# A change to a kernel

A Trainium2 kernel in Tile. Each change is traced through the code before it is run; then its result is given, and at the end why.

## The inputs

From the reference program:

~~~python
D_MODEL = 1024
BATCH = 1
SEQ = 512
DEPTH = 1
DEC_BATCH = 8
DEC_SEQ = 4
PAST_LEN = 4096
PAGE_SIZE = 128
LRU_WIDTH = D_MODEL // 2
LRU_HEADS = 8
LRU_HEAD_DIM = LRU_WIDTH // LRU_HEADS
LRU_CONV = 4
LRU_C = 8.0
SC_WIDTH = D_MODEL // 2
SC_CONV = 3
SSM_WIDTH = D_MODEL // 2
SSM_GROUP = 16
SSM_GROUPS = SSM_WIDTH // SSM_GROUP
SSM_STATE = 64
N_BRANCH = 3
D_FF = 4 * D_MODEL
N_IN = 2 * LRU_WIDTH + 3 * SC_WIDTH + SSM_WIDTH + N_BRANCH * D_MODEL
SPLITS = [LRU_WIDTH, 2 * LRU_WIDTH, 2 * LRU_WIDTH + SC_WIDTH, 2 * LRU_WIDTH + 2 * SC_WIDTH,
          2 * LRU_WIDTH + 3 * SC_WIDTH, 2 * LRU_WIDTH + 3 * SC_WIDTH + SSM_WIDTH]
ALPHA = (2 * DEPTH) ** 0.25
BETA = (8 * DEPTH) ** -0.25
LN_EPS = 1e-5
kernel_name = "hybrid_rglru_shortconv_s5_step"
F32 = jnp.float32
_first_inputs = setup_inputs
_narrow_inputs = setup_inputs
~~~

The reference program's inputs, by name, type and shape:

~~~text
x_prompt: float32 [1, 512, 1024]
x_sample: float32 [8, 4, 1024]
state_lru_conv: float32 [1, 8, 3, 512]
state_lru_h: float32 [1, 8, 512]
state_sconv: float32 [1, 8, 2, 512]
state_ssm_re: float32 [1, 8, 32, 64]
state_ssm_im: float32 [1, 8, 32, 64]
w_in: float32 [1, 1024, 6144]
conv_a_w: float32 [1, 4, 512]
conv_a_b: float32 [1, 512]
gate_x_w: float32 [1, 8, 64, 64]
gate_x_b: float32 [1, 512]
gate_a_w: float32 [1, 8, 64, 64]
gate_a_b: float32 [1, 512]
lru_lambda: float32 [1, 512]
conv_b_w: float32 [1, 3, 512]
ssm_a_re: float32 [1, 32, 64]
ssm_a_im: float32 [1, 32, 64]
ssm_log_dt: float32 [1, 32, 64]
ssm_b_re: float32 [1, 32, 64, 16]
ssm_b_im: float32 [1, 32, 64, 16]
ssm_c_re: float32 [1, 32, 16, 64]
ssm_c_im: float32 [1, 32, 16, 64]
ssm_d: float32 [1, 512]
glu_w: float32 [1, 512, 512]
glu_b: float32 [1, 512]
proj_a: float32 [1, 512, 1024]
proj_b: float32 [1, 512, 1024]
proj_c: float32 [1, 512, 1024]
w_out: float32 [1, 1024, 1024]
ln1_g: float32 [1, 1024]
ln1_b: float32 [1, 1024]
mlp_up: float32 [1, 1024, 4096]
mlp_down: float32 [1, 4096, 1024]
ln2_g: float32 [1, 1024]
ln2_b: float32 [1, 1024]
~~~

## The kernel

This version passes the check below. Parts that the changes do not touch are left out, as marked.

~~~python
import math
from contextlib import ExitStack
import numpy as np
import concourse.bass as bass
import concourse.tile as tile
from concourse import mybir
from concourse._compat import with_exitstack
from concourse.masks import make_identity
F32 = mybir.dt.float32
F32R = mybir.dt.float32r
I32 = mybir.dt.int32
AF = mybir.ActivationFunctionType
ALU = mybir.AluOpType
MUL, ADD, SUB = ALU.mult, ALU.add, ALU.subtract
D = 1024
NB, NS = 8, 4
TS = NB * NS
TP = 512
T = TS + TP
H2 = T // 2
HA = TS + TP // 2
HB = TP // 2
KT = D // 128
NCH = T // 4
ALPHA = 2.0 ** 0.25
EPS = 1e-5
MAGIC = 12582912.0
DFF = 4096
NG = DFF // 512
RAHEAD = 2
W2 = 1
AH1 = 4
UA = [13, 15, 17, 19, 21, 22, 24, 25]
UB = [a + 1 for a in UA]
UC = [a + (2 if a > 18 else 3) for a in UA]
UP = [max(a - 3, UB[i - 2] if i > 1 else 0) for i, a in enumerate(UA)]
K4_FIRST = {"a": (3,), "c": ()}
CP = {}
_o = 0
for _n, _w in (("caw", 16), ("cab", 4), ("gxb", 4), ("gab", 4), ("lam", 4), ("cbw", 12), ("glb", 4),
               ("l1g", 8), ("l1b", 8), ("slc", 96), ("slh", 32), ("ssc", 64),
               ("are", 16), ("aim", 16), ("ldt", 16), ("d", 16), ("h0r", 128), ("h0i", 128)):
    CP[_n] = (_o, _w)
    _o += _w
NCP = _o
ST = {"lc": 0, "lh": 108, "sc": 144, "sr": 216, "si": 360}
NST = 504
def z_blocks():
    us = [20, 21, 22, 23]
    xy = [b for c in range(4) for b in (c, 4 + c)]
    sb = [8, 9, 10, 11]
    cs = [b for c in range(4) for b in (12 + c, 16 + c)]
    return us, xy, sb, cs
@with_exitstack
def kernel_body(ctx: ExitStack, tc: tile.TileContext, I, O):
    nc = tc.nc
    V, S, G, PE = nc.vector, nc.scalar, nc.gpsimd, nc.tensor
    const = ctx.enter_context(tc.tile_pool(name="const", bufs=1))
    slot = ctx.enter_context(tc.tile_pool(name="slot", bufs=14))
    rawp = ctx.enter_context(tc.tile_pool(name="rawp", bufs=3))
    wp = ctx.enter_context(tc.tile_pool(name="wp", bufs=4))
    tp_ = ctx.enter_context(tc.tile_pool(name="tmp", bufs=4))
    small = ctx.enter_context(tc.tile_pool(name="small", bufs=6))
    psb = ctx.enter_context(tc.tile_pool(name="psb", bufs=4, space=bass.MemoryType.PSUM))
    ph1 = ExitStack()
    s1 = ph1.enter_context(tc.tile_pool(name="s1", bufs=1))
    s2 = ph1.enter_context(tc.tile_pool(name="s2", bufs=2))
    def stile(dt=F32, shape=(128, 4, T), name="s"):
        return slot.tile(list(shape), dt, tag="s", name=name)
    def ttile(n=T, name="t"):
        return tp_.tile([128, n], F32, tag="t", name=name)
    def big():
        return psb.tile([128, 2, 512], F32, tag="big", name="big")
    def flat(ps):
        return ps[:, :, 0:H2]
    def two(ap):
        return ap.rearrange("p (h n) -> p h n", h=2)
    NSUB = I["w"].shape[0]
    wst = {"raw": 0, "sub": 0, "r": {}, "hl": {}, "wp2": None, "cnt": -1, "ahead": 2, "lim": 38}
    def w_load(i):
        r = rawp.tile([128, 1024], F32, tag="raw", name="raw")
        nc.sync.dma_start(out=r, in_=I["w"][i])
        wst["r"][i] = r
    def w_raw(i):
        while wst["raw"] <= min(i + RAHEAD, NSUB - 1):
            w_load(wst["raw"])
            wst["raw"] += 1
    def w_split(i, pool=None):
        w_raw(i)
        r = wst["r"].pop(i)
        h, l = wtile(pool)
        S.copy(h, r)
        V.tensor_tensor(l, r, h.bitcast(F32), op=SUB)
        wst["hl"][i] = (h, l)
    def wtile(pool=None):
        if pool is None:
            pool = wp
            if wst["wp2"] is not None:
                wst["cnt"] += 1
                if wst["cnt"] % (4 + W2) >= 4:
                    pool = wst["wp2"]
        h = pool.tile([128, 1024], F32R, tag="wh", name="wh")
        l = pool.tile([128, 1024], F32R, tag="wl", name="wl")
        return h, l
    def wget(i, ahead=None):
        ahead = wst["ahead"] if ahead is None else ahead
        while wst["sub"] <= min(i + ahead, wst["lim"] - 1):
            w_split(wst["sub"])
            wst["sub"] += 1
        return wst["hl"].pop(i)
    cur = [0]
    def wnext(ahead=None):
        r = wget(cur[0], ahead)
        cur[0] += 1
        return r
    def mm3(pairs, first, last, wh, wl, xh, xl):
        for oi, (w, x) in enumerate(((wh, xh), (wh, xl), (wl, xh))):
            for out, a, b in pairs:
                PE.matmul(out, w, x[:, a:b], start=first and oi == 0, stop=last and oi == 2)
    HALVES = ((0, H2), (H2, T))
    PHALVES = ((0, HA), (HA, T))
    def outs_flat(ps):
        return [(ps[:, h, 0:H2], h * H2, (h + 1) * H2) for h in range(2)]
    def outs_p(ps):
        return [(ps[:, 0, 0:HA], 0, HA), (ps[:, 1, TS:HA], HA, T)]
    warm = const.tile([128, 1], F32, name="warm")
# ... lines 127 to 131 left out
    cp = const.tile([128, NCP], F32, name="cp")
    gw = const.tile([128, 2, 4, 128], F32, name="gw")
    def C(n, a=0, b=None):
        o, w = CP[n]
        return cp[:, o + a:o + (w if b is None else b)]
    st = const.tile([128, NST], F32, name="st")
    st_lc = st[:, 0:108].rearrange("p (c b k) -> p c b k", c=4, b=9)
    st_lh = st[:, 108:144].rearrange("p (c b) -> p c b", c=4)
    st_sc = st[:, 144:216].rearrange("p (c b k) -> p c b k", c=4, b=9)
    st_sr = st[:, 216:360].rearrange("p (j b) -> p j b", j=16)
    st_si = st[:, 360:504].rearrange("p (j b) -> p j b", j=16)
    UW = 384
    wu = {}
    for q in range(4):
        r = rawp.tile([128, 1024], F32, tag="raw", name="raw")
# ... lines 147 to 153 left out
        h = wp.tile([128, 1024], F32R, tag="wh", name="wh")
        l = wp.tile([128, 1024], F32R, tag="wl", name="wl")
# ... lines 156 to 167 left out
    ident = const.tile([128, 128], F32, name="ident")
    make_identity(nc, ident)
    def X(k):
        return xh[k // 4][:, k % 4], xl[k // 4][:, k % 4]
    U = stile(shape=(128, 16, NCH), name="U")
    us_t = stile(shape=(128, 4, 4, NCH), name="us_t")
    def us_evac(ct, ps):
        for h in range(2):
            src = ps[:, h, 0:H2].rearrange("p (n s) -> p s n", s=4)
            dst = us_t[:, ct, :, h * (NCH // 2):(h + 1) * (NCH // 2)]
            (S.copy if h else V.tensor_copy)(dst, src)
    ups = [big() for _ in range(3)]
    for q in range(4):
        h, l = wu[q]
# ... lines 182 to 187 left out
    for ct in range(3):
        us_evac(ct, ups[ct])
    def tt(e, o, a, b, op):
        e.tensor_tensor(o, a, b, op=op)
    def ts(e, o, a, s0, s1_, op0, op1=None):
        if op1 is None:
            e.tensor_scalar(o, a, s0, None, op0=op0)
        else:
            e.tensor_scalar(o, a, s0, s1_, op0=op0, op1=op1)
    def ptile(n, name, dt=F32):
        return const.tile([128, n], dt, name=name)
    scr = {"o": 0}
    def stemp(n):
        o = scr["o"]
        scr["o"] += n
        return scr["t"][:, o:o + n]
    def precise_exp(dst, v, n, name):
        k = stemp(n)
        r = stemp(n)
# ... lines 207 to 219 left out
    P = {}
    def params():
# ... lines 222 to 230 left out
        sp = stemp(4)
# ... lines 232 to 241 left out
        V.scalar_tensor_tensor(sp, sp, 2.0, sq, op0=MUL, op1=ADD)
# ... lines 243 to 267 left out
        for c in (c1, c2v, c3):
            V.scalar_tensor_tensor(angf, kk, -c, angf, op0=MUL, op1=ADD)
        r2 = stemp(128)
        sn = const.tile([128, 8, 16], F32, name="sn")
        cn = const.tile([128, 8, 16], F32, name="cn")
        snf = sn.rearrange("p f j -> p (f j)")
        cnf = cn.rearrange("p f j -> p (f j)")
        tt(V, r2, angf, angf, MUL)
        f = [1.0 / math.factorial(i) for i in range(13)]
        ts(V, snf, r2, f[9], -f[7], MUL, ADD)
        for c in (f[5], -f[3], 1.0):
            tt(V, snf, snf, r2, MUL)
            ts(V, snf, snf, c, None, ADD)
        tt(V, snf, snf, angf, MUL)
        ts(V, cnf, r2, -f[10], f[8], MUL, ADD)
        for c in (-f[6], f[4], -f[2], 1.0):
            tt(V, cnf, cnf, r2, MUL)
# ... lines 285 to 301 left out
        A_r = const.tile([128, 16, 4], F32, name="A_r")
        A_i = const.tile([128, 16, 4], F32, name="A_i")
        F_r = const.tile([128, 16, 4], F32, name="F_r")
        F_i = const.tile([128, 16, 4], F32, name="F_i")
        u1, u2 = stemp(16), stemp(16)
        def cmul(orr, oi, ar, ai, br, bi):
            tt(V, u1, ar, br, MUL)
            tt(V, u2, ai, bi, MUL)
            tt(V, orr, u1, u2, SUB)
            tt(V, u1, ar, bi, MUL)
            tt(V, u2, ai, br, MUL)
            tt(V, oi, u1, u2, ADD)
# ... lines 314 to 338 left out
        P.update(A_r=A_r, A_i=A_i, F_r=F_r, F_i=F_i, rho=rho, cn=cn, sn=sn)
    def etable():
        E_r = stile(shape=(128, 16, 128), name="E_r")
        E_i = stile(shape=(128, 16, 128), name="E_i")
        cn, sn = P["cn"], P["sn"]
        G.memset(E_r[:, :, 0:1], 1.0)
        G.memset(E_i[:, :, 0:1], 0.0)
        et = stile(shape=(128, 2, 16, 64), name="Et")
        t1, t2 = et[:, 0], et[:, 1]
        for m in range(7):
            n = 1 << m
            cb = cn[:, m + 1].unsqueeze(2).to_broadcast([128, 16, n])
            sb_ = sn[:, m + 1].unsqueeze(2).to_broadcast([128, 16, n])
            er, ei = E_r[:, :, 0:n], E_i[:, :, 0:n]
            a, b = t1[:, :, 0:n], t2[:, :, 0:n]
            tt(G, a, er, cb, MUL)
            tt(G, b, ei, sb_, MUL)
            tt(G, E_r[:, :, n:2 * n], a, b, SUB)
            tt(G, a, er, sb_, MUL)
            tt(G, b, ei, cb, MUL)
            tt(G, E_i[:, :, n:2 * n], a, b, ADD)
        P.update(E_r=E_r, E_i=E_i)
    ZC, YT = [], []
    SU = {}
    ssr = const.tile([128, 16, NB], F32, name="ssr")
    ssi = const.tile([128, 16, NB], F32, name="ssi")
    def ssm_pre(u):
        j0 = 2 * u
        bc = s1.tile([128, 2, 4, 32], F32, tag="bc", name="bc", bufs=2)
        nc.sync.dma_start(out=bc, in_=I["bc"][:, j0:j0 + 2])
        wt = s1.tile([128, 2, 2, 4, 32], F32, tag="wt", name="wt")
        oo = s2.tile([128, 2, 2, 4, 32], F32, tag="oo", name="oo")
        t1 = s1.tile([128, 2, 4, 32], F32, tag="xc", name="sp1")
        t2 = s1.tile([128, 2, 4, 32], F32, tag="xd", name="sp2")
        nci = s2.tile([128, 2, 32], F32, tag="nci", name="nci")
        sh = [128, 2, 4, 32]
        def cb(x):
            return x[:, j0:j0 + 2].unsqueeze(3).to_broadcast(sh)
        def bb(i):
            return bc[:, :, i].unsqueeze(2).to_broadcast(sh)
        Fr, Fi, Ar, Ai = cb(P["F_r"]), cb(P["F_i"]), cb(P["A_r"]), cb(P["A_i"])
        ts(G, nci, bc[:, :, 3], -1.0, None, MUL)
        nb = nci.unsqueeze(2).to_broadcast(sh)
        tt(G, t1, Fr, bb(0), MUL)
        tt(G, t2, Fi, bb(1), MUL)
        tt(G, wt[:, 0], t1, t2, SUB)
        tt(G, t1, Fr, bb(1), MUL)
        tt(G, t2, Fi, bb(0), MUL)
        tt(G, wt[:, 1], t1, t2, ADD)
        tt(G, t1, Ar, bb(2), MUL)
        tt(G, t2, Ai, nb, MUL)
        tt(G, oo[:, 0], t1, t2, ADD)
        tt(G, t1, Ar, nb, MUL)
        tt(G, t2, Ai, bb(2), MUL)
        tt(G, oo[:, 1], t1, t2, SUB)
        SU[u] = {"bc": bc, "wt": wt, "oo": oo, "nci": nci}
    def ssm_a(u):
        q = SU[u]
        wt, bc, nci = q["wt"], q["bc"], q["nci"]
        pb = big()
        wps, kps = pb[:, 0], pb[:, 1]
        for r in range(2):
            for j in range(2):
                o = (2 * r + j) * 128
                PE.transpose(wps[:, o:o + 128], wt[:, r, j].rearrange("p s c -> p (s c)"), ident)
        W = s1.tile([128, 2, 2, 128], F32, tag="W", name="W")
        S.copy(W.rearrange("p r j n -> p (r j n)"), wps)
        for j in range(2):
            o = kps[:, 32 * j:32 * j + 32]
            PE.matmul(o, wt[:, 0, j].rearrange("p s c -> p (s c)"), bc[:, j, 2], start=True, stop=False)
            PE.matmul(o, wt[:, 1, j].rearrange("p s c -> p (s c)"), nci[:, j], start=False, stop=True)
        M = s1.tile([128, 2, 128], F32, tag="M", name="M")
        G.memset(M, 0.0)
        n = 0
        for s in range(4):
            for sp in range(s, 4):
                qd = 3 - (sp - s)
                dst = M[32 * s:32 * s + 32, :, 32 * sp:32 * sp + 32]
                src = kps[32 * qd:32 * qd + 32, 0:64].rearrange("p (j c) -> p j c", j=2)
                (S.copy if n % 2 else V.tensor_copy)(dst, src)
                n += 1
        for j in range(2):
            V.scalar_tensor_tensor(M[:, j], ident, C("d", 2 * u + j, 2 * u + j + 1), M[:, j], op0=MUL, op1=ADD)
        q["W"], q["M"] = W, M
    def ssm_b(u):
        q = SU[u]
        W = q["W"]
        j0 = 2 * u
        sps = []
        pb = big()
        for r in range(2):
            b = pb[:, r]
            for j in range(2):
                PE.matmul(b[:, j * NCH:(j + 1) * NCH], W[:, r, j], U[:, j0 + j], start=True, stop=True)
            sps.append(b[:, 0:2 * NCH].rearrange("p (j n) -> p j n", j=2))
        V.tensor_copy(ssr[:, j0:j0 + 2], sps[0][:, :, 0:NB])
        V.tensor_copy(ssi[:, j0:j0 + 2], sps[1][:, :, 0:NB])
        sr, si = sps[0][:, :, NB:], sps[1][:, :, NB:]
        er, ei = P["E_r"][:, j0:j0 + 2], P["E_i"][:, j0:j0 + 2]
        X_ = s1.tile([128, 2, 2, 128], F32, tag="X", name="X")
        a = s1.tile([128, 2, 128], F32, tag="xa", name="xa")
        b = s1.tile([128, 2, 128], F32, tag="xb", name="xb")
        c = s1.tile([128, 2, 128], F32, tag="xc", name="xc")
        d = s1.tile([128, 2, 128], F32, tag="xd", name="xd")
        tt(V, a, sr, er, MUL)
        tt(V, b, si, ei, MUL)
        tt(V, c, si, er, MUL)
        tt(V, d, sr, ei, MUL)
        tt(V, X_[:, 0], a, b, ADD)
        tt(V, X_[:, 1], c, d, SUB)
        for j in range(2):
            rb = P["rho"][:, j0 + j:j0 + j + 1].to_broadcast([128, 128])
            for r in range(2):
                V.tensor_tensor_scan(X_[:, r, j], rb, X_[:, r, j], 0.0, op0=MUL, op1=ADD)
        HP = s2.tile([128, 2, 2, 137], F32, tag="HP", name="HP")
        G.memset(HP[:, :, :, 8:9], 0.0)
        G.tensor_copy(HP[:, 0, :, 0:NB], C("h0r", 8 * j0, 8 * j0 + 16).rearrange("p (j b) -> p j b", j=2))
        G.tensor_copy(HP[:, 1, :, 0:NB], C("h0i", 8 * j0, 8 * j0 + 16).rearrange("p (j b) -> p j b", j=2))
        tt(V, a, er, X_[:, 0], MUL)
        tt(V, b, ei, X_[:, 1], MUL)
        tt(V, c, er, X_[:, 1], MUL)
        tt(V, d, ei, X_[:, 0], MUL)
        tt(G, HP[:, 0, :, 9:137], a, b, SUB)
        tt(G, HP[:, 1, :, 9:137], c, d, ADD)
        S.copy(st_sr[:, j0:j0 + 2, 8:9], HP[:, 0, :, 136:137])
        S.copy(st_si[:, j0:j0 + 2, 8:9], HP[:, 1, :, 136:137])
        q["HP"] = HP
    def ssm_c(u):
        q = SU.pop(u)
        M, oo, HP = q["M"], q["oo"], q["HP"]
        b = big()
        y = b[:, 0, 0:2 * NCH].rearrange("p (j n) -> p j n", j=2)
        for j in range(2):
            PE.matmul(y[:, j], M[:, j], U[:, 2 * u + j], start=True, stop=False)
            PE.matmul(y[:, j], oo[:, 0, j].rearrange("p s c -> p (s c)"), HP[:, 0, j, 0:NCH], start=False, stop=False)
            PE.matmul(y[:, j], oo[:, 1, j].rearrange("p s c -> p (s c)"), HP[:, 1, j, 0:NCH], start=False, stop=True)
        if not YT:
            YT.append(stile(shape=(128, 16, NCH), name="Y"))
        Y = YT[0]
        S.activation(Y[:, 2 * u:2 * u + 2], y, AF.Gelu_apprx_tanh)
    def z_move(jj):
        if not ZC:
            ZC.append(stile(shape=(128, 4, 4, NCH), name="zc"))
        zc = ZC[0]
        for s in range(4):
            nc.sync.dma_start(out=zc[32 * jj:32 * jj + 32, :, s], in_=YT[0][32 * s:32 * s + 32, jj:16:4])
    def ssm_state():
        a4r = P["A_r"][:, :, 3].unsqueeze(2).to_broadcast([128, 16, NB])
        a4i = P["A_i"][:, :, 3].unsqueeze(2).to_broadcast([128, 16, NB])
        h0r = C("h0r").rearrange("p (j b) -> p j b", j=16)
        h0i = C("h0i").rearrange("p (j b) -> p j b", j=16)
        a = s1.tile([128, 16, NB], F32, tag="xa", name="fa")
        b = s1.tile([128, 16, NB], F32, tag="xb", name="fb")
        tt(G, a, a4r, h0r, MUL)
        tt(G, b, a4i, h0i, MUL)
        tt(G, a, a, b, SUB)
        tt(G, st_sr[:, :, 0:NB], a, ssr, ADD)
        tt(G, a, a4r, h0i, MUL)
        tt(G, b, a4i, h0r, MUL)
        tt(G, a, a, b, ADD)
        tt(G, st_si[:, :, 0:NB], a, ssi, ADD)
    def z_tile(outs):
        h, l = wnext()
        for k in range(KT):
            a, b = X(k)
            sl = slice(k * 128, k * 128 + 128)
            mm3(outs, k == 0, k == KT - 1, h[:, sl], l[:, sl], a, b)
# ... lines 506 to 509 left out
    def u_move(jj):
        for sx in range(4):
            nc.sync.dma_start(out=U[32 * sx:32 * sx + 32, jj:16:4], in_=us_t[32 * jj:32 * jj + 32, :, sx])
    SL, SH_, SSC = C("slc"), C("slh"), C("ssc")
    aT = stile(name="aT")
    bx = stile(name="bx")
    gy = stile(name="gy")
    xcs = {}
    def a_conv(ct, ps):
        xp = ttile(571, "xp")
        xs = xp[:, 0:56].rearrange("p (b k) -> p b k", b=NB)
        V.tensor_copy(xs[:, :, 0:3], SL[:, 24 * ct:24 * ct + 24].rearrange("p (b k) -> p b k", b=NB))
        V.memset(xp[:, 56:59], 0.0)
        S.copy(xs[:, :, 3:7], ps[:, 0, 0:TS].rearrange("p (b s) -> p b s", b=NB))
        S.copy(two(xp[:, 59:571]), ps[:, :, TS:HA])
        S.copy(st_lc[:, ct, 0:NB], xs[:, :, 4:7])
        S.copy(st_lc[:, ct, NB], xp[:, 568:571])
        def w(k):
            return C("caw", 4 * k + ct, 4 * k + ct + 1)
        acc = ttile(568, "cacc")
        V.tensor_scalar(acc, xp[:, 0:568], w(0), C("cab", ct, ct + 1), op0=MUL, op1=ADD)
        for k in (1, 2):
            V.scalar_tensor_tensor(acc, xp[:, k:568 + k], w(k), acc, op0=MUL, op1=ADD)
        xc = ttile(T, "xc")
        V.scalar_tensor_tensor(xc[:, 0:TS].rearrange("p (b s) -> p b s", b=NB), xs[:, :, 3:7], w(3),
                               acc[:, 0:56].rearrange("p (b k) -> p b k", b=NB)[:, :, 0:4], op0=MUL, op1=ADD)
        V.scalar_tensor_tensor(xc[:, TS:T], xp[:, 59:571], w(3), acc[:, 56:568], op0=MUL, op1=ADD)
        xcs[ct] = xc
    def a_gate(ct):
        xc = xcs.pop(ct)
        hb, c2 = P["hb"], P["c2"]
        tx = ttile(T, "tx")
        for g in range(2):
# ... lines 543 to 545 left out
            if g == 0:
                S.activation(two(tx), flat(ps), AF.Tanh, bias=hb[:, ct:ct + 1], scale=0.5)
                V.scalar_tensor_tensor(bx[:, ct], tx, 1.0, xc, op0=ADD, op1=MUL)
            else:
                ta = ttile(T, "ta")
                S.activation(two(ta), flat(ps), AF.Tanh, bias=hb[:, 4 + ct:5 + ct], scale=0.5)
                S.activation(aT[:, ct], ta, AF.Tanh, bias=c2[:, ct:ct + 1], scale=c2[:, ct:ct + 1])
    AQ = {}
    def a_sqrt():
        AQ["q"] = stile(name="q")
        S.activation(AQ["q"], aT, AF.Sqrt, scale=-1.0)
    def a_coef(ct):
        r = ttile(T, "r")
        ts(G, r, aT[:, ct], -1.0, 1.0, MUL, ADD)
        V.reciprocal(r, r)
        ts(G, aT[:, ct], r, 2.0, -1.0, MUL, ADD)
        tt(V, r, r, AQ["q"][:, ct], MUL)
        tt(V, bx[:, ct], bx[:, ct], r, MUL)
    def a_scan():
        tm = s1.tile([128, 4, NB], F32, tag="tm", name="tm")
        prev = C("slh").rearrange("p (c b) -> p c b", c=4)
        for s in range(4):
            tt(V, tm, aT[:, :, s:TS:4], prev, MUL)
            prev = bx[:, :, s:TS:4]
            tt(V, prev, tm, prev, ADD)
        S.copy(st_lh[:, :, 0:NB], prev)
        for ct in range(4):
            V.tensor_tensor_scan(bx[:, ct, TS:T], aT[:, ct, TS:T], bx[:, ct, TS:T], 0.0, op0=MUL, op1=ADD)
        S.copy(st_lh[:, :, NB:NB + 1], bx[:, :, T - 1:T])
    def a_out(ct):
        tt(V, gy[:, ct], gy[:, ct], bx[:, ct], MUL)
        if ct == 0:
            AQ["ah"], AQ["al"] = stile(F32R, name="ah"), stile(F32R, name="al")
        S.copy(AQ["ah"][:, ct], gy[:, ct])
        tt(V, AQ["al"][:, ct], gy[:, ct], AQ["ah"][:, ct].bitcast(F32), SUB)
    side = {}
    def at(i, f, *a):
        side.setdefault(i, []).append((f, a))
    def run_side(i):
        for f, a in side.pop(i, []):
            f(*a)
    for u in range(8):
        at(UP[u], ssm_pre, u)
        at(UA[u], ssm_a, u)
        at(UB[u], ssm_b, u)
        at(UC[u], ssm_c, u)
    for jj in range(4):
        at(1 + jj, u_move, jj)
        at(30 + jj, z_move, jj)
    for ct in range(4):
        at(2 * ct + 2, a_gate, ct)
        at(9 + ct, a_coef, ct)
        at(14 + ct, a_out, ct)
    at(2, etable)
    side[9].insert(0, (a_sqrt, ()))
    at(13, a_scan)
    at(UB[7], ssm_state)
    at(UC[7], lambda: x_load())
    ti = 0
    for ct in range(4):
        ps = big()
# ... lines 607 to 613 left out
        run_side(ti)
        ti += 1
    sbt = stile(name="sbt")
    for ct in range(4):
        ps = big()
        z_tile(outs_flat(ps))
        S.copy(two(sbt[:, ct]), flat(ps))
        run_side(ti)
        ti += 1
    bh, bl = stile(F32R, name="bh"), stile(F32R, name="bl")
    for ct in range(4):
        ps = big()
        z_tile(outs_p(ps))
        sc = ttile(T, "sc")
        S.copy(sc[:, 0:TS], ps[:, 0, 0:TS])
        S.copy(two(sc[:, TS:T]), ps[:, :, TS:HA])
        run_side(ti)
        ti += 1
        ps = big()
        z_tile(outs_p(ps))
        up = ttile(562, "up")
        us_ = up[:, 0:48].rearrange("p (b k) -> p b k", b=NB)
        V.tensor_copy(us_[:, :, 0:2], SSC[:, 16 * ct:16 * ct + 16].rearrange("p (b k) -> p b k", b=NB))
        V.memset(up[:, 48:50], 0.0)
        tt(V, us_[:, :, 2:6], ps[:, 0, 0:TS].rearrange("p (b s) -> p b s", b=NB),
           sc[:, 0:TS].rearrange("p (b s) -> p b s", b=NB), MUL)
        tt(V, two(up[:, 50:562]), ps[:, :, TS:HA], two(sc[:, TS:T]), MUL)
        S.copy(st_sc[:, ct, 0:NB], us_[:, :, 4:6])
        S.copy(st_sc[:, ct, NB], up[:, 560:562])
        def w(k):
            return C("cbw", 4 * k + ct, 4 * k + ct + 1)
        acc = ttile(560, "bacc")
        V.tensor_scalar(acc, up[:, 0:560], w(0), None, op0=MUL)
        V.scalar_tensor_tensor(acc, up[:, 1:561], w(1), acc, op0=MUL, op1=ADD)
        vv = ttile(T, "vv")
        V.scalar_tensor_tensor(vv[:, 0:TS].rearrange("p (b s) -> p b s", b=NB), us_[:, :, 2:6], w(2),
                               acc[:, 0:48].rearrange("p (b k) -> p b k", b=NB)[:, :, 0:4], op0=MUL, op1=ADD)
        V.scalar_tensor_tensor(vv[:, TS:T], up[:, 50:562], w(2), acc[:, 48:560], op0=MUL, op1=ADD)
        tt(V, vv, vv, sbt[:, ct], MUL)
        S.copy(bh[:, ct], vv)
        tt(V, bl[:, ct], vv, bh[:, ct].bitcast(F32), SUB)
        run_side(ti)
        ti += 1
    N1, N2 = slice(0, H2), slice(H2, T)
    X0 = [[t[i] for t in (xh, xl)] for i in range(2)]
    xq = []
    def x_load():
        for i in range(2):
            xq.append(stile(name="xq"))
            nc.sync.dma_start(out=xq[i], in_=I["xT"][:, 4 * i:4 * i + 4])
    def t_put(t):
        d = stile(F32R, shape=(128, 2, 4, H2), name="Tt")
        S.copy(d[:, 0], t)
        V.tensor_tensor(d[:, 1], t, d[:, 0].bitcast(F32), op=SUB)
        return d
    def t_sum(i):
        a, b = xq
        d, e = ((a, N1), (a, N2), (b, N2), (b, N1))[i], ((a, N2), (b, N2), (b, N2), (b, N1))[i]
        f = (d, d, (a, N1), (b, N2))[i]
        d, e, f = (x[:, :, n] for x, n in (d, e, f))
        tt(V, d, e, f, SUB)
    def t_puts():
        a, b = xq
        return [t_put(x[:, :, n]) for x, n in ((a, N1), (b, N2), (a, N2), (b, N1))]
    def t_make(x):
        sr = srp.tile([128, 2, 4, H2], F32, tag="sr", name="sr")
        u, v = sr[:, 0], sr[:, 1]
        tt(V, u, x[0][:, :, N2], x[0][:, :, N1], SUB)
        r = [t_put(u)]
        tt(V, v, x[1][:, :, N2], u, SUB)
        r.append(t_put(v))
        tt(V, u, x[1][:, :, N2], x[0][:, :, N2], SUB)
        r.append(t_put(u))
        tt(V, v, x[1][:, :, N1], v, SUB)
        r.append(t_put(v))
        return r
    wq = {"prep": [], "n": 0, "live": 0, "t": [], "cap": 4 + W2, "pool": {}, "free": []}
    def pump():
        while wq["live"] < wq["cap"] and wq["n"] < len(wq["prep"]):
            wq["t"].append(wq["prep"][wq["n"]]())
            wq["n"] += 1
            wq["live"] += 1
        if wq["n"] == len(wq["prep"]):
            while wq["live"] < wq["cap"] and wst["sub"] < wst["lim"]:
                w_split(wst["sub"], wq["free"].pop(0))
                wst["sub"] += 1
                wq["live"] += 1
    def take():
        pump()
        return wq["t"].pop(0)
    def done(W):
        wq["live"] -= 1
        wq["free"].append(wq["pool"].pop(id(W[0])))
        pump()
    def raw(i, j):
        w_raw(j)
        return wst["r"][i]
    def split(src, n=1024):
        pool = wq["free"].pop(0)
        h, l = wtile(pool)
        wq["pool"][id(h)] = pool
        S.copy(h[:, 0:n], src)
        V.tensor_tensor(l[:, 0:n], src, h[:, 0:n].bitcast(F32), op=SUB)
        return h, l
    def ready(i):
        W = wst["hl"].pop(i)
        wq["pool"][id(W[0])] = wq["free"].pop(-1)
        return W
    def add_plain(i):
        wq["prep"].append(lambda: ready(i) if i in wst["hl"] else split(raw(i, i)))
    def add_pair(i):
        sd = {}
        def p_s():
            a, b = raw(i, i), raw(i + 1, i)
            sr = srp.tile([128, 2048], F32, tag="sr", name="sr")
            A11, A12, A21, A22 = a[:, 0:512], a[:, 512:], b[:, 0:512], b[:, 512:]
            S1, S2, S3, S4 = (sr[:, 512 * q:512 * q + 512] for q in range(4))
            tt(G, S1, A21, A22, ADD)
            tt(G, S2, S1, A11, SUB)
            tt(G, S3, A11, A21, SUB)
            tt(G, S4, A12, S2, SUB)
            sd["s"] = sr
            return split(sr[:, 0:1024])
        wq["prep"] += [lambda: split(raw(i, i)), p_s, lambda: split(sd["s"][:, 1024:]),
                       lambda: split(raw(i + 1, i)[:, 512:], 512)]
    def prod(out, W, o, x):
        h, l = W
        for k in range(4):
            sl = slice(o + 128 * k, o + 128 * k + 128)
            for oi, (w, y) in enumerate(((h, x[0]), (h, x[1]), (l, x[0]))):
                PE.matmul(out, w[:, sl], y[:, k], start=k == 0 and oi == 0, stop=k == 3 and oi == 2)
    def pair7(X, Tt):
        t = [ttile(T, "rl") for _ in range(2)]
        uu = upp.tile([128, 4, H2], F32, tag="uu", name="uu")
        p1, u2, u3, u4 = (uu[:, i] for i in range(4))
        def Tx(i):
            return [Tt[i][:, 0], Tt[i][:, 1]]
        def mk():
            return big()[:, 0, 0:H2]
# ... lines 753 to 783 left out
    def k4(ps_outs, W, c, kh, kl):
        h, l = W
        for k in range(4):
            sl = slice(k * 256 + c * 128, k * 256 + c * 128 + 128)
            mm3(ps_outs, k == 0, k == 3, h[:, sl], l[:, sl], kh[:, k], kl[:, k])
    def merge_b(kh, kl):
        nonlocal ti
        W = None
        for mt in range(8):
            g = big()
            z_tile(outs_flat(g))
            if mt % 2 == 0:
                W = wnext()
            p = big()
            k4(outs_flat(p), W, mt % 2, kh, kl)
            th = ttile(T, "th")
            S.activation(two(th), flat(g), AF.Tanh, scale=0.5)
            V.scalar_tensor_tensor(two(M_(mt)), two(th), 1.0, flat(p), op0=ADD, op1=MUL)
            run_side(ti)
            ti += 1
    def merge7(kh, kl, k4f, pl, out=None):
        nonlocal ti
        def prj():
            W = take()
            r = []
            for e in range(2):
                r.append(big())
                k4(outs_flat(r[e]), W, e, kh, kl)
            done(W)
            return r
        for q in range(4):
# ... lines 815 to 817 left out
            elif q in pl:
                ps, t, g = [], [ttile(T, "t") for _ in range(2)], []
                for e in range(2):
                    g.append(big())
                    W = take()
# ... lines 823 to 845 left out
    def M_(mt):
        return m[mt // 4][:, mt % 4]
    merge_b(bh, bl)
    ph1.close()
    srp = ctx.enter_context(tc.tile_pool(name="srp", bufs=1))
    upp = ctx.enter_context(tc.tile_pool(name="upp", bufs=1))
    wst["wp2"] = ctx.enter_context(tc.tile_pool(name="wp2", bufs=W2))
# ... lines 853 to 887 left out
    for ct in range(4):
# ... lines 889 to 891 left out
    W = None
    for ct in range(4):
        if ct % 2 == 0:
            W = take()
# ... lines 896 to 902 left out
        S.activation(two(th), flat(ps), AF.Tanh, bias=P["hb"][:, 8 + ct:9 + ct], scale=0.5)
        V.scalar_tensor_tensor(th, th, 1.0, zt, op0=ADD, op1=MUL)
# ... lines 905 to 907 left out
        V.scalar_tensor_tensor(dv, tv, 0.5, cv.bitcast(F32), op0=MUL, op1=SUB)
# ... lines 909 to 918 left out
    def pair_ap(t, mp, a, b):
        return t[mp // 2][:, 2 * (mp % 2):2 * (mp % 2) + 2, a:b]
    TOK = ((0, 32), (32, 160), (160, 288), (288, 416), (416, 544))
    L = {}
    epst = const.tile([128, 1], F32, name="epst")
    V.memset(epst, EPS)
    l1g = const.tile([128, 8], F32, name="l1g")
    ts(V, l1g, C("l1g"), -0.5, None, MUL)
    def ln_T(t):
        c0, c1 = TOK[t]
        n = c1 - c0
        tp = big()
        for ft in range(8):
            o = 128 * (ft % 4)
            PE.transpose(tp[0:n, ft // 4, o:o + 128], x1[ft // 4][:, ft % 4, c0:c1], ident)
        bs = small.tile([128, 2, 6], F32, tag="bs", name="bs")
        for h in range(2):
            V.bn_stats(bs[0:n, h], tp[0:n, h])
        L[t] = [n, tp, bs]
    def ln_rstd(n, bs):
        mv = small.tile([128, 2], F32, tag="mv", name="mv")
        V.bn_aggr(mv[0:n], bs[0:n])
        rs = small.tile([128, 4], F32, tag="rs", name="rs")
        v, y, q, nm = (rs[0:n, i:i + 1] for i in range(4))
        mu = mv[0:n, 0:1]
        S.activation(y, mv[0:n, 1:2], AF.Sqrt, bias=epst[0:n])
        ts(V, v, mv[0:n, 1:2], EPS, None, ADD)
        V.reciprocal(y, y)
        V.scalar_tensor_tensor(q, y, v, y, op0=MUL, op1=MUL)
        V.scalar_tensor_tensor(y, q, 3.0, y, op0=SUB, op1=MUL)
        return mu, y, nm
    def ln1_N(t):
        n, tp, bs = L[t]
        mu, y, nm = ln_rstd(n, bs)
        V.scalar_tensor_tensor(nm, mu, -1.0, y, op0=MUL, op1=MUL)
        xn = stile(shape=(128, 2, 512), name="xn")
        S.activation(xn[0:n], tp[0:n], AF.Identity, bias=nm, scale=y)
        L[t] = [n, xn]
    def ln1_B(t):
# ... lines 958 to 970 left out
        for a in range(2):
            S.copy(x1h[a][:, :, c0:c1], x1[a][:, :, c0:c1])
            tt(G, x1l[a][:, :, c0:c1], x1[a][:, :, c0:c1], x1h[a][:, :, c0:c1].bitcast(F32), SUB)
    def kmm(outs, W, nk, kw, c, xs, k0, K):
        h, l = W
        for k in range(nk):
            sl = slice(k * kw + c, k * kw + c + 128)
            kk = k0 + k
            mm3(outs, kk == 0, kk == K - 1, h[:, sl], l[:, sl], xs[0][kk // 4][:, kk % 4], xs[1][kk // 4][:, kk % 4])
    def tokmm(out, W, xs, k0, K, c0, first):
        h, l = W
        for k in range(2):
            kk = k0 + k
            xa, xb = (x[kk // 4][:, kk % 4, c0:c0 + 128] for x in xs)
            sl = slice(512 * k, 512 * k + 512)
            for oi, (x, w) in enumerate(((xa, h), (xa, l), (xb, h))):
                PE.matmul(out, x, w[:, sl], start=first and kk == 0 and oi == 0, stop=kk == K - 1 and oi == 2)
    def wo_A():
        for mp in range(4):
            ps = big()
            for e in range(2):
                kmm([(ps[:, e, 0:HA], 0, HA)], wnext(), KT, 128, 0, (mh, ml), 0, KT)
            r = pair_ap(x1, mp, 0, HA)
            V.scalar_tensor_tensor(r, r, ALPHA, ps[:, :, 0:HA], op0=MUL, op1=ADD)
    bsB = [small.tile([128, 2, 6], F32, tag="bs", name="bs") for _ in range(2)]
    wob = {}
    def wo_B(i):
# ... lines 998 to 1000 left out
        W = wnext()
# ... lines 1002 to 1046 left out
    def up_pair(g, q):
        if g not in fs:
            fs[g] = ([stile(F32R, name="fh")], [stile(F32R, name="fl")])
        fh, fl = fs[g][0][0], fs[g][1][0]
        t = pair7(X1, Tt1)
        for e in range(2):
            f, v = 2 * q + e, t[e]
            S.activation(v, v, AF.Relu)
            S.activation(v, v, AF.Square)
            S.copy(fh[:, f], v)
            tt(V, fl[:, f], v, fh[:, f].bitcast(F32), SUB)
    def down_mp(g, mp, W):
        for e in range(2):
            ps = big()
            kmm(outs_flat(ps), W, 4, 256, 128 * e, fs[g], 0, 4)
            dst = two(x1[mp // 2][:, 2 * (mp % 2) + e])
            V.scalar_tensor_tensor(dst, dst, ALPHA if g == 0 else 1.0, flat(ps), op0=MUL, op1=ADD)
# ... lines 1064 to 1072 left out
    for g in range(2, NG):
        for q in range(2):
            for mp in (2 * q, 2 * q + 1):
                W = take()
# ... lines 1077 to 1081 left out
    def downh(Ws, g, a, b, ln=()):
        n = b - a
        for mp in range(4):
            ps = big()
            for e in range(2):
                kmm([(ps[:, e, 0:n], a, b)], Ws[mp], 4, 256, 128 * e, fs[g], 0, 4)
            r = pair_ap(x1, mp, a, b)
            V.tensor_tensor(r, r, ps[:, :, 0:n], op=ADD)
            if mp < len(ln):
                ln_T(ln[mp])
                ln2_N(ln[mp])
# ... lines 1093 to 1112 left out
    def wslot():
        i = cur[0]
        cur[0] += 1
        assert wst["sub"] == i
        w_raw(i)
        wst["sub"] += 1
        r = wst["r"].pop(i)
        t = stile(F32R, shape=(128, 2, 1024), name="w7")
        S.copy(t[:, 0], r)
        V.tensor_tensor(t[:, 1], r, t[:, 0].bitcast(F32), op=SUB)
        return t[:, 0], t[:, 1]
    def toklast(out, c, c0):
        for e in range(2):
            h, l = W7[2 * c + e]
            for k in range(4):
                xa, xb = (x[0][:, k, c0:c0 + 128] for x in fs[g7])
                sl = slice(256 * k, 256 * k + 256)
                for oi, (x, w) in enumerate(((xa, h), (xa, l), (xb, h))):
                    PE.matmul(out[:, 256 * e:256 * e + 256], x, w[:, sl], start=False, stop=e == 1 and k == 3 and oi == 2)
# ... lines 1132 to 1142 left out
    for t in (3, 4):
        c0, c1 = TOK[t]
        ps = [big() for _ in range(2)]
        bs = small.tile([128, 2, 6], F32, tag="bs", name="bs")
# ... lines 1147 to 1153 left out
def _layout(i):
    f = np.float32
    def A(n):
        return np.asarray(i[n], dtype=f)
# ... lines 1158 to 1160 left out
    def k8(w, cols):
        return w[:, cols].reshape(8, 128, -1).transpose(1, 0, 2).reshape(128, -1)
    def blk(w, b):
        return k8(w, slice(128 * b, 128 * b + 128))
    def k4(w, c):
        return w[:, 256 * c:256 * c + 256].reshape(4, 128, 256).transpose(1, 0, 2).reshape(128, 1024)
    us, xy, sb, cs = z_blocks()
# ... lines 1168 to 1170 left out
        subs.append(np.concatenate([u3[q], np.zeros((128, 256), f)], axis=1))
# ... lines 1172 to 1175 left out
    def merge(base, p, k4f=None):
        for q in range(4):
            z = [blk(w_in, base + 2 * q), blk(w_in, base + 2 * q + 1)]
            w4 = [k4(p, q)]
            if k4f is None:
                subs.extend(z[:1] + w4 + z[1:])
            else:
                subs.extend(w4 + z if q in k4f else z + w4)
# ... lines 1184 to 1197 left out
    def ups(g):
        for b in range(4):
            subs.append(blk(mu, 4 * g + b))
    def downs(g):
        for c in range(4):
            subs.append(k4(md[512 * g:512 * g + 512], c))
# ... lines 1204 to 1215 left out
    def fm(v):
        return v.reshape(-1, 128).T
    def gp(v):
        return v.reshape(16, 128).T
    cols = {
# ... lines 1221 to 1229 left out
        "d": np.tile(A("ssm_d")[0].reshape(16, 32).T, (4, 1)),
# ... lines 1231 to 1252 left out
def _unlayout(y, st):
    lc = st[:, 0:108].reshape(128, 4, 9, 3).transpose(2, 3, 1, 0).reshape(9, 3, 512)
    lh = st[:, 108:144].reshape(128, 4, 9).transpose(2, 1, 0).reshape(9, 512)
    sc = st[:, 144:216].reshape(128, 4, 9, 2).transpose(2, 3, 1, 0).reshape(9, 2, 512)
    sr = st[:, 216:360].reshape(128, 16, 9).transpose(2, 1, 0).reshape(9, 32, 64)
    si = st[:, 360:504].reshape(128, 16, 9).transpose(2, 1, 0).reshape(9, 32, 64)
    ys, yp = y[:TS].reshape(NB, NS, D), y[TS:].reshape(1, TP, D)
    states = (lc, lh, sc, sr, si)
    return (yp, ys) + tuple(np.ascontiguousarray(s[8:9][None]) for s in states) + \
        tuple(np.ascontiguousarray(s[0:8][None]) for s in states)
def kernel(**inputs):
# ... lines 1264 to 1268 left out
    I = {k: nc.dram_tensor(f"in_{k}_dram", v.shape, F32, kind="ExternalInput").ap() for k, v in lay.items()}
    O = {
        "y": nc.dram_tensor("out_0_dram", (T, D), F32, kind="ExternalOutput").ap(),
        "st": nc.dram_tensor("out_1_dram", (128, NST), F32, kind="ExternalOutput").ap(),
# ... lines 1273 to 1278 left out
~~~

## The check

Each version is built for the chip and then run in the instruction-level simulator with its race detector on. The run must end, and the outputs must be finite and agree with the reference within bounds. A version can fail by a data race, a semaphore race, a deadlock, NaN or inf, wrong values, a read of memory that it has not written, or a refusal by the build. The simulator fills memory that was never written with NaN and refuses most reads of bytes that still belong to an earlier tile. Tile gives a tile its slot at its first write; tiles of one tag take their slots in the order in which the code first writes them, while other ready work may be reordered; a deadlock over slots is found when the kernel is built. The race detector takes semaphore waits and drains, with what follows from them, as order. Queue order serves between TensorE's matmuls and transposes, except in the row-tile case below; on another engine it does not order a compute instruction's write after an earlier compute instruction's read, whatever the distance. It also counts as data races, when nothing orders them, two engines on one PSUM bank and 32-partition quadrant, reads included; two matmuls from different row tiles of one tiling mode into one bank and quadrant; and two Pool instructions in which different Q7 cores both read or both write the same 16 partitions, the cores being counted from each operand's start partition. A wait on an engine's compute instruction covers its earlier compute instructions. Most reads of SBUF or PSUM bytes last written under another tensor's name are refused, padding included.

## Change 1, to the kernel above

~~~diff
--- before.py
+++ after.py
@@ -30,10 +30,10 @@
 RAHEAD = 2
 W2 = 1
 AH1 = 4
-UA = [13, 15, 17, 19, 21, 22, 24, 25]
+UA = [10, 13, 16, 18, 20, 21, 23, 24]
 UB = [a + 1 for a in UA]
 UC = [a + (2 if a > 18 else 3) for a in UA]
-UP = [max(a - 3, UB[i - 2] if i > 1 else 0) for i, a in enumerate(UA)]
+UP = [max(a - 3, UA[i - 1] if i else 0) for i, a in enumerate(UA)]
 K4_FIRST = {"a": (3,), "c": ()}
 CP = {}
 _o = 0
@@ -175,7 +175,7 @@
         for h in range(2):
             src = ps[:, h, 0:H2].rearrange("p (n s) -> p s n", s=4)
             dst = us_t[:, ct, :, h * (NCH // 2):(h + 1) * (NCH // 2)]
-            (S.copy if h else V.tensor_copy)(dst, src)
+            S.copy(dst, src)
     ups = [big() for _ in range(3)]
     for q in range(4):
         h, l = wu[q]
@@ -268,10 +268,8 @@
         for c in (c1, c2v, c3):
             V.scalar_tensor_tensor(angf, kk, -c, angf, op0=MUL, op1=ADD)
         r2 = stemp(128)
-        sn = const.tile([128, 8, 16], F32, name="sn")
-        cn = const.tile([128, 8, 16], F32, name="cn")
-        snf = sn.rearrange("p f j -> p (f j)")
-        cnf = cn.rearrange("p f j -> p (f j)")
+        snf, cnf = stemp(128), stemp(128)
+        sn, cn = (x.rearrange("p (f j) -> p f j", f=8) for x in (snf, cnf))
         tt(V, r2, angf, angf, MUL)
         f = [1.0 / math.factorial(i) for i in range(13)]
         ts(V, snf, r2, f[9], -f[7], MUL, ADD)
@@ -351,15 +349,19 @@
             sb_ = sn[:, m + 1].unsqueeze(2).to_broadcast([128, 16, n])
             er, ei = E_r[:, :, 0:n], E_i[:, :, 0:n]
             a, b = t1[:, :, 0:n], t2[:, :, 0:n]
-            tt(G, a, er, cb, MUL)
-            tt(G, b, ei, sb_, MUL)
-            tt(G, E_r[:, :, n:2 * n], a, b, SUB)
-            tt(G, a, er, sb_, MUL)
-            tt(G, b, ei, cb, MUL)
-            tt(G, E_i[:, :, n:2 * n], a, b, ADD)
+            e = V if m < 4 else G
+            tt(e, a, er, cb, MUL)
+            tt(e, b, ei, sb_, MUL)
+            tt(e, E_r[:, :, n:2 * n], a, b, SUB)
+            tt(e, a, er, sb_, MUL)
+            tt(e, b, ei, cb, MUL)
+            tt(e, E_i[:, :, n:2 * n], a, b, ADD)
         P.update(E_r=E_r, E_i=E_i)
     ZC, YT = [], []
     SU = {}
+    MM = [s1.tile([128, 2, 128], F32, tag=f"M{i}", name="M") for i in range(2)]
+    for M_z in MM:
+        G.memset(M_z, 0.0)
     ssr = const.tile([128, 16, NB], F32, name="ssr")
     ssi = const.tile([128, 16, NB], F32, name="ssi")
     def ssm_pre(u):
@@ -368,8 +370,7 @@
         nc.sync.dma_start(out=bc, in_=I["bc"][:, j0:j0 + 2])
         wt = s1.tile([128, 2, 2, 4, 32], F32, tag="wt", name="wt")
         oo = s2.tile([128, 2, 2, 4, 32], F32, tag="oo", name="oo")
-        t1 = s1.tile([128, 2, 4, 32], F32, tag="xc", name="sp1")
-        t2 = s1.tile([128, 2, 4, 32], F32, tag="xd", name="sp2")
+        t2 = s1.tile([128, 2, 4, 32], F32, tag="sp", name="sp")
         nci = s2.tile([128, 2, 32], F32, tag="nci", name="nci")
         sh = [128, 2, 4, 32]
         def cb(x):
@@ -379,18 +380,11 @@
         Fr, Fi, Ar, Ai = cb(P["F_r"]), cb(P["F_i"]), cb(P["A_r"]), cb(P["A_i"])
         ts(G, nci, bc[:, :, 3], -1.0, None, MUL)
         nb = nci.unsqueeze(2).to_broadcast(sh)
-        tt(G, t1, Fr, bb(0), MUL)
-        tt(G, t2, Fi, bb(1), MUL)
-        tt(G, wt[:, 0], t1, t2, SUB)
-        tt(G, t1, Fr, bb(1), MUL)
-        tt(G, t2, Fi, bb(0), MUL)
-        tt(G, wt[:, 1], t1, t2, ADD)
-        tt(G, t1, Ar, bb(2), MUL)
-        tt(G, t2, Ai, nb, MUL)
-        tt(G, oo[:, 0], t1, t2, ADD)
-        tt(G, t1, Ar, nb, MUL)
-        tt(G, t2, Ai, bb(2), MUL)
-        tt(G, oo[:, 1], t1, t2, SUB)
+        for d, x, y, p, q, op in ((wt[:, 0], Fr, bb(0), Fi, bb(1), SUB), (wt[:, 1], Fr, bb(1), Fi, bb(0), ADD),
+                                  (oo[:, 0], Ar, bb(2), Ai, nb, ADD), (oo[:, 1], Ar, nb, Ai, bb(2), SUB)):
+            tt(G, d, x, y, MUL)
+            tt(G, t2, p, q, MUL)
+            tt(G, d, d, t2, op)
         SU[u] = {"bc": bc, "wt": wt, "oo": oo, "nci": nci}
     def ssm_a(u):
         q = SU[u]
@@ -401,22 +395,18 @@
             for j in range(2):
                 o = (2 * r + j) * 128
                 PE.transpose(wps[:, o:o + 128], wt[:, r, j].rearrange("p s c -> p (s c)"), ident)
-        W = s1.tile([128, 2, 2, 128], F32, tag="W", name="W")
-        S.copy(W.rearrange("p r j n -> p (r j n)"), wps)
         for j in range(2):
             o = kps[:, 32 * j:32 * j + 32]
             PE.matmul(o, wt[:, 0, j].rearrange("p s c -> p (s c)"), bc[:, j, 2], start=True, stop=False)
             PE.matmul(o, wt[:, 1, j].rearrange("p s c -> p (s c)"), nci[:, j], start=False, stop=True)
-        M = s1.tile([128, 2, 128], F32, tag="M", name="M")
-        G.memset(M, 0.0)
-        n = 0
+        W = s1.tile([128, 2, 2, 128], F32, tag="W", name="W")
+        S.copy(W.rearrange("p r j n -> p (r j n)"), wps)
+        M = MM[u % 2]
         for s in range(4):
             for sp in range(s, 4):
                 qd = 3 - (sp - s)
-                dst = M[32 * s:32 * s + 32, :, 32 * sp:32 * sp + 32]
-                src = kps[32 * qd:32 * qd + 32, 0:64].rearrange("p (j c) -> p j c", j=2)
-                (S.copy if n % 2 else V.tensor_copy)(dst, src)
-                n += 1
+                S.copy(M[32 * s:32 * s + 32, :, 32 * sp:32 * sp + 32],
+                       kps[32 * qd:32 * qd + 32, 0:64].rearrange("p (j c) -> p j c", j=2))
         for j in range(2):
             V.scalar_tensor_tensor(M[:, j], ident, C("d", 2 * u + j, 2 * u + j + 1), M[:, j], op0=MUL, op1=ADD)
         q["W"], q["M"] = W, M
@@ -424,28 +414,19 @@
         q = SU[u]
         W = q["W"]
         j0 = 2 * u
-        sps = []
         pb = big()
         for r in range(2):
-            b = pb[:, r]
             for j in range(2):
-                PE.matmul(b[:, j * NCH:(j + 1) * NCH], W[:, r, j], U[:, j0 + j], start=True, stop=True)
-            sps.append(b[:, 0:2 * NCH].rearrange("p (j n) -> p j n", j=2))
-        V.tensor_copy(ssr[:, j0:j0 + 2], sps[0][:, :, 0:NB])
-        V.tensor_copy(ssi[:, j0:j0 + 2], sps[1][:, :, 0:NB])
-        sr, si = sps[0][:, :, NB:], sps[1][:, :, NB:]
-        er, ei = P["E_r"][:, j0:j0 + 2], P["E_i"][:, j0:j0 + 2]
-        X_ = s1.tile([128, 2, 2, 128], F32, tag="X", name="X")
-        a = s1.tile([128, 2, 128], F32, tag="xa", name="xa")
-        b = s1.tile([128, 2, 128], F32, tag="xb", name="xb")
-        c = s1.tile([128, 2, 128], F32, tag="xc", name="xc")
-        d = s1.tile([128, 2, 128], F32, tag="xd", name="xd")
-        tt(V, a, sr, er, MUL)
-        tt(V, b, si, ei, MUL)
-        tt(V, c, si, er, MUL)
-        tt(V, d, sr, ei, MUL)
-        tt(V, X_[:, 0], a, b, ADD)
-        tt(V, X_[:, 1], c, d, SUB)
+                PE.matmul(pb[:, r, j * NCH:(j + 1) * NCH], W[:, r, j], U[:, j0 + j], start=True, stop=True)
+        sv = pb[:, :, 0:2 * NCH].rearrange("p r (j n) -> p r j n", j=2)
+        S.copy(ssr[:, j0:j0 + 2], sv[:, 0, :, 0:NB])
+        S.copy(ssi[:, j0:j0 + 2], sv[:, 1, :, 0:NB])
+        er, ei = (P[n][:, j0:j0 + 2].unsqueeze(1).to_broadcast([128, 2, 2, 128]) for n in ("E_r", "E_i"))
+        X_, x, y = (s1.tile([128, 2, 2, 128], F32, tag=n, name=n) for n in ("X", "xx", "xy"))
+        tt(V, x, sv[:, :, :, NB:], er, MUL)
+        tt(V, y, sv[:, :, :, NB:], ei, MUL)
+        tt(V, X_[:, 0], x[:, 0], y[:, 1], ADD)
+        tt(V, X_[:, 1], x[:, 1], y[:, 0], SUB)
         for j in range(2):
             rb = P["rho"][:, j0 + j:j0 + j + 1].to_broadcast([128, 128])
             for r in range(2):
@@ -454,19 +435,17 @@
         G.memset(HP[:, :, :, 8:9], 0.0)
         G.tensor_copy(HP[:, 0, :, 0:NB], C("h0r", 8 * j0, 8 * j0 + 16).rearrange("p (j b) -> p j b", j=2))
         G.tensor_copy(HP[:, 1, :, 0:NB], C("h0i", 8 * j0, 8 * j0 + 16).rearrange("p (j b) -> p j b", j=2))
-        tt(V, a, er, X_[:, 0], MUL)
-        tt(V, b, ei, X_[:, 1], MUL)
-        tt(V, c, er, X_[:, 1], MUL)
-        tt(V, d, ei, X_[:, 0], MUL)
-        tt(G, HP[:, 0, :, 9:137], a, b, SUB)
-        tt(G, HP[:, 1, :, 9:137], c, d, ADD)
-        S.copy(st_sr[:, j0:j0 + 2, 8:9], HP[:, 0, :, 136:137])
-        S.copy(st_si[:, j0:j0 + 2, 8:9], HP[:, 1, :, 136:137])
+        tt(V, x, X_, er, MUL)
+        tt(V, y, X_, ei, MUL)
+        tt(G, HP[:, 0, :, 9:137], x[:, 0], y[:, 1], SUB)
+        tt(G, HP[:, 1, :, 9:137], x[:, 1], y[:, 0], ADD)
         q["HP"] = HP
     def ssm_c(u):
         q = SU.pop(u)
         M, oo, HP = q["M"], q["oo"], q["HP"]
         b = big()
+        S.copy(st_sr[:, 2 * u:2 * u + 2, 8:9], HP[:, 0, :, 136:137])
+        S.copy(st_si[:, 2 * u:2 * u + 2, 8:9], HP[:, 1, :, 136:137])
         y = b[:, 0, 0:2 * NCH].rearrange("p (j n) -> p j n", j=2)
         for j in range(2):
             PE.matmul(y[:, j], M[:, j], U[:, 2 * u + j], start=True, stop=False)
@@ -487,8 +466,8 @@
         a4i = P["A_i"][:, :, 3].unsqueeze(2).to_broadcast([128, 16, NB])
         h0r = C("h0r").rearrange("p (j b) -> p j b", j=16)
         h0i = C("h0i").rearrange("p (j b) -> p j b", j=16)
-        a = s1.tile([128, 16, NB], F32, tag="xa", name="fa")
-        b = s1.tile([128, 16, NB], F32, tag="xb", name="fb")
+        a = s1.tile([128, 16, NB], F32, tag="sp", name="fa")
+        b = s1.tile([128, 16, NB], F32, tag="W", name="fb")
         tt(G, a, a4r, h0r, MUL)
         tt(G, b, a4i, h0i, MUL)
         tt(G, a, a, b, SUB)
@@ -518,7 +497,7 @@
     def a_conv(ct, ps):
         xp = ttile(571, "xp")
         xs = xp[:, 0:56].rearrange("p (b k) -> p b k", b=NB)
-        V.tensor_copy(xs[:, :, 0:3], SL[:, 24 * ct:24 * ct + 24].rearrange("p (b k) -> p b k", b=NB))
+        S.copy(xs[:, :, 0:3], SL[:, 24 * ct:24 * ct + 24].rearrange("p (b k) -> p b k", b=NB))
         V.memset(xp[:, 56:59], 0.0)
         S.copy(xs[:, :, 3:7], ps[:, 0, 0:TS].rearrange("p (b s) -> p b s", b=NB))
         S.copy(two(xp[:, 59:571]), ps[:, :, TS:HA])
@@ -527,7 +506,7 @@
         def w(k):
             return C("caw", 4 * k + ct, 4 * k + ct + 1)
         acc = ttile(568, "cacc")
-        V.tensor_scalar(acc, xp[:, 0:568], w(0), C("cab", ct, ct + 1), op0=MUL, op1=ADD)
+        S.activation(acc, xp[:, 0:568], AF.Identity, bias=C("cab", ct, ct + 1), scale=w(0))
         for k in (1, 2):
             V.scalar_tensor_tensor(acc, xp[:, k:568 + k], w(k), acc, op0=MUL, op1=ADD)
         xc = ttile(T, "xc")
@@ -554,13 +533,16 @@
     def a_sqrt():
         AQ["q"] = stile(name="q")
         S.activation(AQ["q"], aT, AF.Sqrt, scale=-1.0)
-    def a_coef(ct):
-        r = ttile(T, "r")
+    def a_rec(ct):
+        if "r" not in AQ:
+            AQ["r"] = stile(name="r")
+        r = AQ["r"][:, ct]
         ts(G, r, aT[:, ct], -1.0, 1.0, MUL, ADD)
         V.reciprocal(r, r)
-        ts(G, aT[:, ct], r, 2.0, -1.0, MUL, ADD)
-        tt(V, r, r, AQ["q"][:, ct], MUL)
         tt(V, bx[:, ct], bx[:, ct], r, MUL)
+    def a_coef(ct):
+        ts(G, aT[:, ct], AQ["r"][:, ct], 2.0, -1.0, MUL, ADD)
+        tt(V, bx[:, ct], bx[:, ct], AQ["q"][:, ct], MUL)
     def a_scan():
         tm = s1.tile([128, 4, NB], F32, tag="tm", name="tm")
         prev = C("slh").rearrange("p (c b) -> p c b", c=4)
@@ -594,6 +576,7 @@
         at(30 + jj, z_move, jj)
     for ct in range(4):
         at(2 * ct + 2, a_gate, ct)
+        at(2 * ct + 3, a_rec, ct)
         at(9 + ct, a_coef, ct)
         at(14 + ct, a_out, ct)
     at(2, etable)
@@ -621,6 +604,9 @@
         run_side(ti)
         ti += 1
     bh, bl = stile(F32R, name="bh"), stile(F32R, name="bl")
+    def b_split(ct, vv):
+        S.copy(bh[:, ct], vv)
+        tt(V, bl[:, ct], vv, bh[:, ct].bitcast(F32), SUB)
     for ct in range(4):
         ps = big()
         z_tile(outs_p(ps))
@@ -633,13 +619,13 @@
         z_tile(outs_p(ps))
         up = ttile(562, "up")
         us_ = up[:, 0:48].rearrange("p (b k) -> p b k", b=NB)
-        V.tensor_copy(us_[:, :, 0:2], SSC[:, 16 * ct:16 * ct + 16].rearrange("p (b k) -> p b k", b=NB))
+        S.copy(us_[:, :, 0:2], SSC[:, 16 * ct:16 * ct + 16].rearrange("p (b k) -> p b k", b=NB))
         V.memset(up[:, 48:50], 0.0)
         tt(V, us_[:, :, 2:6], ps[:, 0, 0:TS].rearrange("p (b s) -> p b s", b=NB),
            sc[:, 0:TS].rearrange("p (b s) -> p b s", b=NB), MUL)
         tt(V, two(up[:, 50:562]), ps[:, :, TS:HA], two(sc[:, TS:T]), MUL)
-        S.copy(st_sc[:, ct, 0:NB], us_[:, :, 4:6])
-        S.copy(st_sc[:, ct, NB], up[:, 560:562])
+        V.tensor_copy(st_sc[:, ct, 0:NB], us_[:, :, 4:6])
+        V.tensor_copy(st_sc[:, ct, NB], up[:, 560:562])
         def w(k):
             return C("cbw", 4 * k + ct, 4 * k + ct + 1)
         acc = ttile(560, "bacc")
@@ -650,10 +636,9 @@
                                acc[:, 0:48].rearrange("p (b k) -> p b k", b=NB)[:, :, 0:4], op0=MUL, op1=ADD)
         V.scalar_tensor_tensor(vv[:, TS:T], up[:, 50:562], w(2), acc[:, 48:560], op0=MUL, op1=ADD)
         tt(V, vv, vv, sbt[:, ct], MUL)
-        S.copy(bh[:, ct], vv)
-        tt(V, bl[:, ct], vv, bh[:, ct].bitcast(F32), SUB)
         run_side(ti)
         ti += 1
+        at(ti, b_split, ct, vv)
     N1, N2 = slice(0, H2), slice(H2, T)
     X0 = [[t[i] for t in (xh, xl)] for i in range(2)]
     xq = []
~~~

### Trace

1. The hunks, in order.
 - `UA`, `UP`: side-work indices of the SSM stages.
 - `us_evac`: both halves move to ScalarE.
 - `params`: `sn`, `cn` become views of two `stemp(128)`.
 - `etable`: levels m < 4 go to VectorE.
 - `MM`: two persistent tiles, tags `M0`, `M1`, zeroed once.
 - `ssm_pre`: one temporary, tag `sp`, in-place combining.
 - `ssm_a`: W copy after the K matmuls, all M copies on ScalarE, no memset.
 - `ssm_b`: four-dimensional products, tags `xx`, `xy`; state copies move to `ssm_c`.
 - `ssm_state`: tags `sp`, `W`.
 - `a_conv`: two operations to ScalarE.
 - `a_rec` split from `a_coef`, with new slot tile `r`.
 - `b_split`: the `bh`/`bl` writes are deferred through `at(ti, ...)`.
 - cs loop: one copy to ScalarE, two to VectorE.

2. Indices. UA = 10,13,16,18,20,21,23,24; UB = 11,14,17,19,21,22,24,25; UC = 13,16,19,21,22,23,25,26; UP = 7,10,13,16,18,20,21,23. Does `ssm_pre(u)` overwrite the single `wt` before `ssm_a(u-1)` reads it? At 10, 13, 16, 18, 20, 21 and 23 both fall on one index, and the `for u` loop registers `ssm_a(u-1)` first. `wt` is ordered.

3. `oo` has two buffers. `ssm_pre(4)` at 18 needs the slot of `oo(2)`, whose reader `ssm_c(2)` is emitted at 19. `ssm_c(2)` needs M(2), HP(2) and U, all produced by 17, so nothing it needs follows `ssm_pre(4)`. The wait is finite. `oo(5)` at 20 waits for `ssm_c(3)` at 21, and `oo(6)` at 21 for `ssm_c(4)` at 22, on the same terms.

4. `W` has one buffer. `ssm_a(5)` and `ssm_b(4)` share index 21, with u = 4 registered first; 24 has `ssm_b(6)` before `ssm_a(7)`. Consistent.

5. `M = MM[u % 2]`: is stale content left in it? The copies rewrite every block with sp >= s; the blocks below stay 0 because `ident` times d is 0 there. Reuse: `ssm_a(2)` at 16 follows `ssm_c(0)` at 13; `ssm_a(5)` and `ssm_c(3)` meet at 21 with u = 3 first. Right values.

6. `ssm_b` algebra: x = (sr·er, si·er), y = (sr·ei, si·ei). `x[:, 0]` + `y[:, 1]` is sr·er + si·ei, and `x[:, 1]` − `y[:, 0]` is si·er − sr·ei, as before. The second pair gives er·X0 − ei·X1 and er·X1 + ei·X0. Each VectorE product takes one input from PSUM and one from SBUF, and the Trainium skill allows VectorE at most one tensor input from PSUM. Legal.

7. `ssm_pre` now writes `d`, then `t2`, then combines in place; the same four results follow. `ssm_state` at 25 comes after `ssm_b(7)` in registration order, so `ssr` is complete, and `fb` in tag `W` takes the slot after W(7) is read.

8. `a_rec`, `a_coef`: side[9] runs `a_sqrt`, `a_coef(0)`, then `a_rec(3)`. `a_sqrt` reads all of `aT` before `a_coef(0)` overwrites column 0; `a_rec(3)` reads column 3, still original. bx·r·q and 2r − 1 agree with the old formulas.

9. Scratch: `sn` and `cn` add 256 columns to `scr["t"]`, whose allocation is left out, so no verdict rests on it. Printed pools: s1 loses four 1 KiB temporaries and the 1 KiB M, gains `xx`, `xy` (2 KiB each), `sp` 1 KiB and two M tiles of 1 KiB; const loses 1 KiB. Net growth is about 1 KiB.

10. Slots of tag `s`, 14 in all. After `a_scan` the live tiles are xh and xl (4, assumed from the left-out load), U, bx, gy, E_r, E_i, sbt, Y: 11. Then ah, al, bh make 14, and bl waits for bx or gy, freed by `a_out(3)` at 17. Does `a_out(3)` need anything held by a waiting `vv` in tag `t`? It uses only gy, bx, ah, al. No cycle there.

11. `b_split`. The text is `run_side(ti)`, `ti += 1`, `at(ti, b_split, ct, vv)`. For ct = 0 the cs tiles are ti 12 and 13, and the split is registered for 14. At 14 the next trip's first `run_side(ti)` runs it. For ct = 1 it is 16, for ct = 2 it is 18; each runs inside the cs loop.

12. Last trip, ct = 3: tiles 18 and 19, `run_side(19)`, ti = 20, `at(20, b_split, 3, vv)`. The loop ends. Who calls `run_side(20)`? Between the loop and `merge_b(bh, bl)` the printed lines only define functions and the lists `X0`, `xq`, `wq`; the call is inside `merge_b`.

13. Body of `merge_b`, mt = 0: `z_tile(outs_flat(g))`, `W = wnext()`, `p = big()`, `k4(outs_flat(p), W, mt % 2, kh, kl)`, the tanh, the combining, and only then `run_side(ti)` with ti = 20. `k4` loops k = 0..3 and passes `kh[:, k]`, `kl[:, k]`. At k = 3 that is `bh[:, 3]` and `bl[:, 3]`, columns written by nothing but `b_split(3)`.

14. Could dependency tracking repair the order? Tile derives read-after-write from code order. The matmuls of mt = 0 are traced before the writes of column 3, so the relation becomes write-after-read: the write is made to wait for the read. `bh` and `bl` have their slots through columns 0..2, so the tiles exist, but column 3 holds what an earlier tile of tag `s` left there, or unwritten bytes. The old code split `vv` before `run_side(19)`, so all four columns stood before `merge_b`.

15. Remaining: `b_split` itself splits the same `vv` by value, with arguments bound at registration, so no late-binding fault adds to it. The st_sc copies on VectorE read `us_` and `up` after their writes.

16. Weighing. The read of `bh[:, 3]` and `bl[:, 3]` at mt = 0 precedes its only writer on every schedule. The simulator refuses bytes of an earlier tile; where none was, the bytes hold its NaN fill. The unseen scratch size is a lesser risk. The forecast is a read of memory not yet written under that tile.

Verdict before the run: it reads memory that it has not written, or goes out of bounds (chance of passing: 4 in 100).

### Result

The version read memory that it had not written, or went out of bounds.

~~~text
RuntimeError: Attempt to read data for sbuf tensor bh_1512 (id: 136) accessed memory that's potentially conflicting with
  - aT_565 (line 69, id: 56)
~~~

## Trying a fix

Steps 12 to 14 found this fault. `bh_1512` is `bh`, read by `k4` at mt = 0 before `b_split(3)`, queued for index 20, writes column 3; `aT_565` is the earlier tile of tag `s` in those bytes. A repair must trace that last split before `merge_b(bh, bl)`.

~~~diff
--- before.py
+++ after.py
@@ -639,5 +639,8 @@
         run_side(ti)
         ti += 1
-        at(ti, b_split, ct, vv)
+        if ct < 3:
+            at(ti, b_split, ct, vv)
+        else:
+            b_split(ct, vv)
     N1, N2 = slice(0, H2), slice(H2, T)
     X0 = [[t[i] for t in (xh, xl)] for i in range(2)]
~~~

Columns 0 to 2 are still split inside the next trips, and column 3 is now split right after `run_side(19)`, so `merge_b` finds all four columns written. No tile or slot is added, and `vv` of the last trip is released earlier. What could remain is a fault later in the run that the first one hid, in the side work from index 20 on; the printed slot orders there form no cycle, so passing is likely. Chance of passing: 87 in 100.

The patched version passed the check.

The run confirms that tracing `b_split(3)` ahead of `merge_b(bh, bl)` cures the fault; the patched version was not run on a chip. It gives up the deferral of one column out of four. "A repair must trace that last split before `merge_b(bh, bl)`" is too strict: a call inside `merge_b`, ahead of the first `k4`, also writes column 3 before its reader. The change's other hunks were not tested alone.

## Why change 1 failed

The deciding rule comes from the code's order: Tile derives dependencies in trace order, so a later write can only wait for the earlier read. The refusal of another tile's bytes comes from the check. In the kernel before the change, `S.copy(bh[:, ct], vv)` ran before `run_side(ti)`, ahead of `merge_b`.

A chip would be harmed too (not run): the code makes the matmuls multiply by stale `aT` bytes.

The trace in hindsight. Steps 12 to 14 decided it, and by the true cause. These statements are false, all harmless. Step 1, "both halves move to ScalarE": only half 0 moves, as `(S.copy if h else V.tensor_copy)` already put half 1 there. Step 12, "only define functions and the lists `X0`, `xq`, `wq`": `N1` and `N2` are assigned there too, and `wq` is a dict. Step 6, "Each VectorE product takes one input from PSUM and one from SBUF": this holds for the two products that read `sv`, but the second pair, `tt(V, x, X_, er, MUL)` and `tt(V, y, X_, ei, MUL)`, takes both inputs from SBUF; the operations stay legal. The slot count of step 10 and the net 1 KiB of step 9 recount correctly. Step 10 assumed four `xh`/`xl` slots and step 9 left the size of `scr["t"]` open. The patched version keeps both, so in the simulator they bring no fault.

To carry over. When a write is deferred to a later index of a side-work queue, find for every loop trip, the last above all, which call drains that index, and check that it is traced before the first reader of those bytes.
